# A change to a kernel

A Trainium2 kernel in raw Bass. Each change is traced through the code before it is run; then its result is given, and at the end why.

## The inputs

From the reference program:

~~~python
D_MODEL = 1024
BATCH = 1
SEQ = 512
DEPTH = 2
N_MIXERS = 3
N_A = len(range(0, DEPTH, N_MIXERS))
N_B = len(range(1, DEPTH, N_MIXERS))
N_C = len(range(2, DEPTH, N_MIXERS))
N_SUBLAYERS = 3
N_MOD = 3
CONV_WIDTH = 31
N_HEADS = 16
HEAD_DIM = D_MODEL // N_HEADS
Q_BLOCK = 128
POOL_WINDOWS = (2, 4, 8, 16)
POOL_GROUPS = len(POOL_WINDOWS)
POOL_GROUP_DIM = D_MODEL // POOL_GROUPS
D_FF = ((8 * D_MODEL // 3 + 127) // 128) * 128
EPS = 1e-6
kernel_name = "hybrid_conv_stickbreak_pool_macaron"
_drawn_inputs = setup_inputs
def setup_inputs(seed: int = 0) -> dict:
    key = jax.random.key(seed)
    ks = jax.random.split(key, 26)
    n = lambda k, shape, s: jax.random.normal(k, shape, jnp.float32) * s
    D, F, G = D_MODEL, D_FF, POOL_GROUP_DIM
    return {
        "x": n(ks[0], (BATCH, SEQ, D), 1.0),
        "c": n(ks[1], (BATCH, D), 1.0),
        "cond_w": n(ks[2], (D, D), D ** -0.5),
        "cond_b": n(ks[3], (D,), 0.02),
        "ada_w": n(ks[4], (DEPTH, D, N_SUBLAYERS * N_MOD * D), 0.1 * D ** -0.5),
        "ada_b": n(ks[5], (DEPTH, N_SUBLAYERS * N_MOD * D), 0.02),
        "norm_g": 1.0 + n(ks[6], (DEPTH, N_SUBLAYERS, D), 0.02),
        "ffn_w1": n(ks[7], (DEPTH, 2, D, F), D ** -0.5),
        "ffn_w3": n(ks[8], (DEPTH, 2, D, F), D ** -0.5),
        "ffn_w2": n(ks[9], (DEPTH, 2, F, D), F ** -0.5),
        "a_w_in": n(ks[10], (N_A, D, 2 * D), D ** -0.5),
        "a_b_in": n(ks[11], (N_A, 2 * D), 0.02),
        "a_dw": n(ks[12], (N_A, CONV_WIDTH, D), CONV_WIDTH ** -0.5),
        "a_dw_b": n(ks[13], (N_A, D), 0.02),
        "a_ln_g": 1.0 + n(ks[14], (N_A, D), 0.02),
        "a_ln_b": n(ks[15], (N_A, D), 0.02),
        "a_w_out": n(ks[16], (N_A, D, D), D ** -0.5),
        "a_b_out": n(ks[17], (N_A, D), 0.02),
        "b_w_qkv": n(ks[18], (N_B, D, 3 * D), D ** -0.5),
        "b_q_g": 1.0 + n(ks[19], (N_B, HEAD_DIM), 0.02),
        "b_k_g": 1.0 + n(ks[20], (N_B, HEAD_DIM), 0.02),
        "b_w_o": n(ks[21], (N_B, D, D), D ** -0.5),
        "p_w": n(ks[22], (N_C, POOL_GROUPS, G, G), G ** -0.5),
        "p_b": n(ks[23], (N_C, POOL_GROUPS, G), 0.02),
        "p_scale": 1.0 + n(ks[24], (N_C, D), 0.1),
    }
def setup_inputs(seed=0):
    import zlib
    import numpy as np
    out = dict(_drawn_inputs(seed))
    spreads = {}
    factors = {'cond_b': 8.0,
     'a_b_in': 4.394,
     'a_ln_g': 4.194,
     'a_ln_b': 4.71,
     'a_b_out': 2.816,
     'b_q_g': 8.0,
     'b_k_g': 22.63}
    for name, (base, spread) in spreads.items():
        noise = np.random.default_rng([zlib.crc32(name.encode()), seed]).standard_normal(out[name].shape)
        drawn = base * np.exp(spread * noise) if base else spread * noise
        out[name] = __import__('jax').numpy.asarray(drawn.astype(out[name].dtype))
    for name, factor in factors.items():
        out[name] = (out[name] * factor).astype(out[name].dtype)
    return out
~~~

## The kernel

This version passes the check below. Parts that the changes do not touch are left out, as marked.

~~~python
from contextlib import ExitStack
import numpy as np
import concourse.bass as bass
from concourse import mybir
F32 = mybir.dt.float32
F32R = mybir.dt.float32r
ALU = mybir.AluOpType
ACT = mybir.ActivationFunctionType
P = 128
S = 512
D = 1024
F = 2816
KD = D // P
# ... lines 14 to 23 stand in the diff
EXP_LN_SET = 6
NEG = -1.0e30
SLAB = KD * 2 * P
DOWN = HF * P
GW = 512
NFFN = 4
PIECE = [slice(512, 1280), slice(0, 512)]
QL = S + (S - P) + P + (S - 2 * P)
N_UP = [0, 50, 88, 142]
N_DOWN = [n + KF for n in N_UP]
N_CONV = N_DOWN[0] + 2 * KD
N_OUT = N_CONV + KD
N_QKV = N_DOWN[2] + 2 * KD
N_WO = N_QKV + 12
assert N_UP[1] == N_OUT + 4 and N_UP[2] == N_DOWN[1] + 2 * KD and N_UP[3] == N_WO + 4
# ... lines 39 to 51 left out
def trunk(nc, x_in, up_in, down_in, mix_in, ada_in, vec_in, dw_in, dwb_in, con_in, ind_in, sel_in, out):
    ctx = ExitStack()
    with ctx:
        def sb(name, shape, dt=F32):
            return ctx.enter_context(nc.sbuf_tensor(name, shape, dt))
        def sem(name):
            return ctx.enter_context(nc.semaphore(name))
# ... lines 59 to 62 left out
        with nc.sbuf_tensor("sq_tmp", [P, 2, S], F32) as sq_tmp:
            pass
        parts = sb("parts", [P, 2, S], F32R)
        ss = sb("ss", [P, S])
        ada_acc = sb("ada_acc", [P, GW])
        acc_hi, acc_lo = parts[:, 0, :], parts[:, 1, :]
        fac_hi, fac_lo = parts[:, 0, :], parts[:, 1, :]
        ident = sb("ident", [P, P])
        ones = sb("ones", [P, P])
        ones_r = sb("ones_r", [P, P], F32R)
        st_r = sb("st_r", [P, 4], F32R)
        vec = sb("vec", [P, NVEC])
        mods = sb("mods", [P, 2 * 9 * KD])
        e_pre = sb("e_pre", [P, KD])
        e_col = sb("e_col", [P, KD])
# ... lines 78 to 84 stand in the diff
        raw = [raw0, None]
        wsp = [w0, None]
        with ExitStack() as scope:
            def ov(name, shape, dt=F32):
                return scope.enter_context(nc.sbuf_tensor(name, shape, dt))
# ... lines 90 to 92 left out
            g_hi = ov("g_hi", [P, KF, S], F32R)
            g_lo = ov("g_lo", [P, KF, S], F32R)
# ... lines 95 to 97 left out
        with ExitStack() as scope:
# ... lines 99 to 102 left out
            v_sum = ov("v_sum", [P, S])
            prod = ov("prod", [P, KD, S])
            u_blk = ov("u_blk", [P, 2, 4, S + PBM - 1])
# ... lines 106 to 109 left out
        with ExitStack() as scope:
# ... lines 111 to 120 left out
            v_lo = ov("v_lo", [P, 4, D], F32R)
            con = ov("con", [P, 4, P], F32R)
        with ExitStack() as scope:
            ov("pad_d", [P, 3 * SLAB])
            sel = ov("sel", [32, KD, P], F32R)
            y = ov("y", [32, 4, S])
            y_hi = ov("y_hi", [32, S], F32R)
            y_lo = ov("y_lo", [32, S], F32R)
            sel_f = ov("sel_f", [32, KD, P])
            con_f = ov("con_f", [P, 4, P])
            ind = ov("ind", [P, KD, 32])
        ps = ctx.enter_context(nc.psum_tensor("ps", [P, 8, S], F32))
        pair = [[ps[:, 0, :], ps[:, 1, :]], [ps[:, 2, :], ps[:, 3, :]]]
        down_ps = [ps[:, 4, :], ps[:, 5, :]]
# ... lines 135 to 140 stand in the diff
        stage_s = [sem(f"stage_in{i}") for i in range(6)]
        raw_s = [sem("raw0_in"), sem("raw1_in")]
        ada_s = sem("ada_in")
        dw_s = sem("dw_in")
        con_s = sem("con_in")
# ... lines 146 to 149 left out
        slab_done = sem("slab_done")
        half_done = sem("half_done")
        ada_step = sem("ada_step")
        start_pe = sem("start_pe")
        acch_done = sem("acch_done")
        accl_done = sem("accl_done")
        ada_sum = sem("ada_sum")
        mod_done = sem("mod_done")
# ... lines 158 to 164 stand in the diff
        fac_step = sem("fac_step")
        facr_step = sem("facr_step")
        gs_done = sem("gs_done")
        gate_done = sem("gate_done")
# ... lines 169 to 181 left out
        u_done = sem("u_done")
        ublk_s = [sem(f"ublk_in{i}") for i in range(2)]
# ... lines 184 to 190 left out
        tapp_done = sem("tapp_done")
        v_done = sem("v_done")
        pad_done = sem("pad_done")
        vsum_step = sem("vsum_step")
        mean_done = sem("mean_done")
        vc_done = sem("vc_done")
# ... lines 197 to 226 left out
        def mod(layer, sub, which, i=0, n=KD):
            at = ((layer * 3 + sub) * 3 + which) * KD + i
            return mods[:, at:at + n]
        def f32(ap):
            return ap.bitcast(F32)
        def z_of(t, p):
            base = 3 * S * (t % 2)
# ... lines 234 to 245 stand in the diff
        def _(sp):
            def load(n, src, cols=SLAB):
                if n >= 2:
                    sp.wait_ge(lo_done, n - 1)
                sp.dma_start(raw[n % 2][:, 0:cols], src).then_inc(raw_s[n % 2], 16)
            def load_ada(a):
                sp.wait_ge(ada_step, 4 * a + (STEP0 - 48))
                sp.dma_start(ada_raw[:, :, :].rearrange("p k n -> p (k n)"), ada_in[a, :, :]).then_inc(ada_s, 16)
            def up_loads(j, i, ada):
                for s in range(2):
                    sp.wait_ge(lo_done, N_UP[j] + 2 * i + s + 1)
                    sp.dma_start(raw[s][:, :], up_in[KF * j + 2 * i + 2 + s, :, :]).then_inc(raw_s[s], 16)
                    if ada:
                        load_ada(2 * (Q_FFN[j] + i) + s)
            def ffn_loads(j):
# ... lines 261 to 271 left out
                for lo_i, hi_i in ((1, 7), (7, KD)) if j == 0 else ((1, KD),):
                    with sp.Fori(lo_i, hi_i) as i:
                        for s in range(2):
                            sp.wait_ge(lo_done, N_DOWN[j] + 2 * i - 1 + s)
# ... lines 276 to 279 left out
            sp.dma_start(vec[:, :], vec_in).then_inc(vec_s, 16)
            sp.dma_start(ident[:, :], con_in[:, 0, :]).then_inc(vec_s, 16)
            for a in range(12):
                g = a // 2 - 3
                if a >= 6:
                    sp.wait_ge(ada_step, sum(START_ROWS[:g]) + (START_ROWS[g] if a % 2 else 4))
                if a >= 6 and a % 2:
                    sp.wait_ge(start_pe, g + 1)
                sp.dma_start(stage[a % 6][:, :, :].rearrange("p k n -> p (k n)"), ada_in[a, :, :]) \
                    .then_inc(stage_s[a % 6], 16)
                if a == 5:
                    for i in range(2):
                        sp.dma_start(x[:, 4 * i:4 * i + 4, :], x_in[:, 4 * i:4 * i + 4, :]).then_inc(x_in_s[i], 16)
# ... lines 293 to 308 stand in the diff
            sp.dma_start(dw[:, :, :], dw_in).then_inc(dw_s, 16)
# ... lines 310 to 316 stand in the diff
                load(N_UP[1] + s, up_in[KF + s, :, :])
            ffn_loads(1)
            for s in range(2):
                load(N_UP[2] + s, up_in[2 * KF + s, :, :])
            ffn_loads(2)
            for s in range(12):
                load(N_QKV + s, mix_in[12 + s, :, :])
                if s == 1:
                    sp.wait_ge(x_done, 4 * KD)
                    sp.dma_start(con_f[:, :, :], con_in).then_inc(con_s, 16)
                    sp.dma_start(ind[:, :, :], ind_in).then_inc(con_s, 16)
                    sp.dma_start(sel_f[:, :, :], sel_in).then_inc(con_s, 16)
            load(N_WO, mix_in[24, :, :])
            sp.wait_ge(cum_done, 2 * HEADS)
# ... lines 331 to 335 left out
            for d in range(KD):
                sp.wait_ge(x_done, 5 * KD + d + 1)
                sp.dma_start(out[:, d, :], x[:, d, :]).then_inc(out_s, 16)
            sp.wait_ge(out_s, 16 * KD)
        @block.gpsimd
        def _(pool):
            pool.memset(eps_col, EPS).then_inc(ones_done, 1)
            pool.memset(ones[:, :], 1.0).then_inc(ones_done, 1)
            def squares(m, c):
                if c == 0 or c == KD - 1:
                    return
                pool.wait_ge(sq_done, KD * m + c + 1)
                if c > 1:
                    pool.wait_ge(ss_step, ss_steps(m) + c - 1)
                a = sq_tmp[:, 0, :] if c == 1 else ss[:, :]
                pool.tensor_tensor(ss[:, :], a, sq_tmp[:, c % 2, :], ALU.add).then_inc(ss_step, 1)
            def h_odds(m):
                for c in range(1, KD, 2):
                    pool.wait_ge(hhi_done, KD * m + c + 1)
                    pool.tensor_tensor(h_lo[:, c, :], t_buf(c), f32(h_hi[:, c, :]), ALU.subtract) \
                        .then_inc(h_odd_done, 1)
            def acc_lows(j, n):
                with pool.Fori(0, n) as i:
                    pool.wait_ge(acch_done, i + (N_SPLIT[j] + 1))
                    pool.tensor_tensor(acc_lo, ada_acc[:, :], f32(acc_hi), ALU.subtract).then_inc(accl_done, 1)
# ... lines 361 to 364 left out
            for c in range(KD):
                squares(1, c)
            h_odds(1)
            def v_add(c):
# ... lines 369 to 374 stand in the diff
            pool.wait_ge(dw_s, 32)
            def tap_matrices(c):
                if c >= 2:
                    pool.wait_ge(tapp_done, c - 1)
                n = 4 * PB[c]
                pool.tensor_tensor(
                    taps_w[:, c % 2, 0:n * 32].rearrange("p (t m) -> p t m", t=n),
# ... lines 382 to 399 stand in the diff
                h_odds(m)
                if m < 5:
                    acc_lows(m - 2, min(Q_BODIES[m - 2], 10))
            def sp_low(t):
# ... lines 404 to 406 left out
                pool.tensor_tensor(sp_lo[:, PIECE[0]], sp_abs[:, t % 2, PIECE[0]], f32(sp_hi[:, PIECE[0]]),
                                   ALU.subtract).then_inc(splo_b_done, 1)
            def a_low(t):
# ... lines 410 to 412 left out
                pool.tensor_tensor(a_lo[:, :], a_f[:, :], f32(a_hi[:, :]), ALU.subtract).then_inc(alo_done, 1)
# ... lines 414 to 422 left out
        def _(act):
            def hi(n, cols=SLAB):
                act.wait_ge(raw_s[n % 2], 16 * (n // 2 + 1))
                if n >= 2:
                    act.wait_ge(slab_done, n - 1)
# ... lines 428 to 436 stand in the diff
            def table():
# ... lines 438 to 443 stand in the diff
            def h_his(m, layer, sub):
                for c in range(KD):
                    act.wait_ge(t_done, KD * m + c + 1)
                    shift = mod(layer, sub, 0, c, 1)
# ... lines 448 to 453 left out
            def up_step(j, i, s, split=True, ada=False):
# ... lines 455 to 458 left out
                act.wait_ge(slab_done, n + 1)
                act.activation(act_tmp[:, s, :], pair[s][0], ACT.Silu).then_inc(silu_done, 1)
# ... lines 461 to 465 left out
            def ffn(j, m, nxt, last=False):
# ... lines 467 to 482 left out
                for d in range(KD):
# ... lines 484 to 488 left out
                    if not last:
                        square(m, d, x[:, d, :], x_done, KD * max(0, m - 2) + d + 1)
                if not last:
                    hi(nxt + 1)
            act.wait_ge(ones_done, 2)
            act.activation(st[:, 21:22], ones[:, 0:1], ACT.Silu)
            act.wait_ge(mod_done, 2)
            act.activation(e_col[:, :], e_pre[:, :], ACT.Silu).then_inc(e_done, 1)
            for c in range(KD):
                square(0, c, x[:, c, :], x_in_s[c // 4], 16)
            table()
            root(0)
            hi(N_UP[0])
            hi(N_UP[0] + 1)
            h_his(0, 0, 0)
# ... lines 504 to 515 stand in the diff
                if c >= 1:
# ... lines 517 to 526 stand in the diff
                act.activation(t_buf(c), t_buf(c), ACT.Silu, scale=vcol("ln_g", c),
                               bias=vcol("ln_b", c)).then_inc(yact_done, 1)
                act.wait_ge(yact_done, c + 1)
                act.activation(h_hi[:, c, :], t_buf(c), ACT.Copy).then_inc(hhi_done, 1)
            def out_steps(n0, m, nxt):
                for i in range(4):
                    if i < 2:
                        hi(n0 + i + 2)
                    elif i == 2:
                        hi(nxt)
                    for d in (2 * i, 2 * i + 1):
                        square(m, d, x[:, d, :], x_done, KD * (m - 2) + d + 1)
                hi(nxt + 1)
# ... lines 540 to 549 left out
            def y_root(g):
                act.wait_ge(yv_done, g + 1)
                act.activation(y[:, 1, :], y[:, 0, :], ACT.Sqrt).then_inc(ysq_done, 1)
            for s in range(12):
                if s < 11:
                    hi(N_QKV + s + 2)
                if s < 8:
                    for c in (2 * s, 2 * s + 1):
# ... lines 558 to 560 left out
                        act.activation(sq_tmp[:, c % 2, :], qk[:, c, :], ACT.Square).then_inc(qksq_done, 1)
                else:
                    act.wait_ge(slab_done, N_QKV + s + 1)
# ... lines 564 to 571 left out
            def o_high(t):
                act.wait_ge(av_done, t + 1)
                q = slice(HD * (t % 2), HD * (t % 2) + HD)
                act.activation(h_hi[q, t // 2, :], ps[q, 6 + t % 2, :], ACT.Copy).then_inc(ohi_done, 1)
# ... lines 576 to 584 left out
            for t in range(HEADS):
                if t == 0:
                    act.wait_ge(bc_done, 2 * KD)
                for p in range(2):
# ... lines 589 to 596 left out
                    act.activation(w, w, ACT.Ln, bias=ones[:, 0:1]).then_inc(ln_step, 1)
# ... lines 598 to 611 left out
        def _(dve):
            def lo(n, cols=SLAB):
                dve.wait_ge(hi_done, n + 1)
                dve.tensor_tensor(wsp[n % 2][:, 1, 0:cols], raw[n % 2][:, 0:cols], f32(wsp[n % 2][:, 0, 0:cols]), ALU.subtract) \
                    .then_inc(lo_done, 1)
            def ada_half(q, s, buf, acc, rows=4):
                for k in range(rows):
# ... lines 619 to 621 left out
                    if s == 0 and k == 0:
                        dve.tensor_scalar(acc, buf[:, k, :], w, None, ALU.mult).then_inc(ada_step, 1)
                    else:
                        dve.wait_ge(ada_step, a)
                        dve.scalar_tensor_tensor(out=acc, in0=buf[:, k, :], scalar=w, in1=acc, op0=ALU.mult,
                                                 op1=ALU.add).then_inc(ada_step, 1)
            def ada_take(q):
                dve.wait_ge(ada_sum, q + 1)
                if isinstance(q, int) and q < 2:
                    dst, b = e_pre[:, 4 * q:4 * q + 4], vcol("cond_b", 4 * q, 4)
                else:
# ... lines 633 to 642 stand in the diff
                dve.wait_ge(vec_step, 4 * m + 3)
                dve.scalar_tensor_tensor(out=y1, in0=y1, scalar=-0.5, in1=vv, op0=ALU.mult, op1=ALU.mult) \
                    .then_inc(vec_step, 1)
                dve.wait_ge(vec_step, 4 * m + 4)
                dve.scalar_tensor_tensor(out=sd, in0=y1, scalar=1.5, in1=y0, op0=ALU.add, op1=ALU.mult) \
# ... lines 648 to 650 left out
                for part in range(2):
                    if part == 1:
                        dve.tensor_tensor(y0, sd, f32(st_r[:, :]), ALU.subtract).then_inc(facr_step, 1)
                    dve.wait_ge(facr_step, 2 * m + part + 1)
                    dve.tensor_tensor(
# ... lines 656 to 658 left out
                        ALU.mult).then_inc(rdiag_done, 1)
            def h_lows(m, layer, sub):
                dve.wait_ge(mod_done, 2 + 18 * layer + 6 * sub + 4)
                dve.scalar_tensor_tensor(out=gs[:, :], in0=mod(layer, sub, 1), scalar=1.0,
                                         in1=vcol("norm_g", (3 * layer + sub) * KD, KD), op0=ALU.add,
                                         op1=ALU.mult).then_inc(gs_done, 1)
# ... lines 665 to 668 left out
                for c in range(0, KD, 2):
                    for b in (c, c + 1):
# ... lines 671 to 674 left out
                        dve.scalar_tensor_tensor(out=t_buf(b), in0=x[:, b, :], scalar=gs[:, b:b + 1],
                                                 in1=row, op0=ALU.mult, op1=ALU.mult).then_inc(t_done, 1)
# ... lines 677 to 680 left out
            def gate(layer, sub, k, factor_):
                dve.wait_ge(mod_done, 2 + 18 * layer + 6 * sub + 6)
                dve.tensor_scalar(gt[:, :], mod(layer, sub, 2), 1.0, factor_, ALU.add, ALU.mult).then_inc(gate_done, 1)
                dve.wait_ge(gate_done, k)
            def x_add(d, src):
                dve.scalar_tensor_tensor(out=x[:, d, :], in0=src, scalar=gt[:, d:d + 1], in1=x[:, d, :],
                                         op0=ALU.mult, op1=ALU.add).then_inc(x_done, 1)
            def up_step(j, i, s, ada, split=True, take=True):
# ... lines 689 to 691 left out
                dve.tensor_tensor(act_tmp[:, s, :], act_tmp[:, s, :], pair[s][1], ALU.mult).then_inc(g_full, 1)
# ... lines 693 to 742 left out
            dve.tensor_copy(ones_r[:, :], ones[:, :]).then_inc(ones_done, 1)
# ... lines 744 to 766 left out
            for b in range(2):
                last = dve.memset(u[:, b, 0:W - 1], 0.0)
                last.then_inc(pad_done, 1)
# ... lines 770 to 774 left out
            def taps(c, lo_t, hi_t):
                for t in range(lo_t, hi_t):
                    src = u[:, c % 2, t:t + S]
                    w = dw[:, c, t:t + 1]
                    dst = v[:, c, :] if t % 2 == 0 else v_odd[:, :]
                    if t == 0:
                        dve.tensor_scalar(dst, src, w, vcol("dw_b", c), ALU.mult, ALU.add).then_inc(tap_step, 1)
                    elif t >= 2:
                        if t == 3:
                            dve.wait_ge(tap_one, c + 1)
                        else:
                            dve.wait_ge(tap_step, tap_steps(c, max(2, t - 1)))
                        dve.scalar_tensor_tensor(out=dst, in0=src, scalar=w, in1=dst, op0=ALU.mult, op1=ALU.add) \
                            .then_inc(tap_step, 1)
            def combine(c):
# ... lines 790 to 795 stand in the diff
                    dve.wait_ge(ublk_s[c % 2], 256 * (c // 2))
                    dve.wait_ge(tap_one, c - 1)
                dve.scalar_tensor_tensor(out=u[:, c % 2, W - 1:], in0=pair[c % 2][0], scalar=vcol("b_in", c),
                                         in1=act_tmp[:, c % 2, :], op0=ALU.add, op1=ALU.mult).then_inc(u_done, 1)
                dve.wait_ge(u_done, c + 1)
# ... lines 801 to 836 stand in the diff
                    dve.tensor_tensor(h_lo[:, b, :], t_buf(b), f32(h_hi[:, b, :]), ALU.subtract) \
                        .then_inc(h_done, 1)
            gate(0, 1, 2, 1.0)
            dve.tensor_tensor(gb[:, :], gt[:, :], vcol("b_out", 0, KD), ALU.mult).then_inc(gb_done, 1)
            dve.wait_ge(gb_done, 1)
            for d in range(KD):
                dve.tensor_scalar(x[:, d, :], x[:, d, :], gb[:, d:d + 1], None, ALU.add).then_inc(bo_step, 1)
            dve.wait_ge(bo_step, KD)
            for i in range(4):
                if i < 2:
                    lo(N_OUT + i + 2)
                elif i == 2:
                    lo(N_UP[1])
                for b in range(2):
                    if b == 0 and i >= 1:
                        dve.wait_ge(half_done, i)
                    else:
                        dve.wait_ge(slab_done, N_OUT + i + 1)
# ... lines 855 to 866 left out
            def head_factors(g):
                dve.wait_ge(ind_done, KD * (g + 1))
                dve.tensor_scalar(y[:, 0, :], ps[0:32, 6 + g, :], 1.0 / HD, EPS, ALU.mult, ALU.add).then_inc(yv_done, 1)
# ... lines 870 to 872 left out
                dve.tensor_tensor(y[:, 3, :], y[:, 2, :], y[:, 2, :], ALU.mult).then_inc(yn_step, 1)
                dve.wait_ge(yn_step, 4 * g + 2)
                dve.scalar_tensor_tensor(out=y[:, 3, :], in0=y[:, 3, :], scalar=-0.5, in1=y[:, 0, :], op0=ALU.mult,
                                         op1=ALU.mult).then_inc(yn_step, 1)
                dve.wait_ge(yn_step, 4 * g + 3)
                dve.scalar_tensor_tensor(out=y[:, 3, :], in0=y[:, 3, :], scalar=1.5, in1=y[:, 2, :], op0=ALU.add,
                                         op1=ALU.mult).then_inc(yn_step, 1)
# ... lines 880 to 884 left out
                dve.tensor_tensor(y_lo[:, :], y[:, 3, :], f32(y_hi[:, :]), ALU.subtract).then_inc(y_done, 1)
# ... lines 886 to 889 left out
            for s in range(12):
# ... lines 891 to 895 left out
                else:
                    for b in range(2):
                        dve.wait_ge(vhi_done, 2 * (s - 8) + b + 1)
                        at = (slice(None), slice(2 * b, 2 * b + 2), slice(256 * (s - 8), 256 * (s - 7)))
# ... lines 900 to 965 left out
            for i in range(4):
                if i < 2:
                    lo(N_WO + i + 2)
                elif i == 2:
                    lo(N_UP[3])
                for b in range(2):
                    if b == 0 and i >= 1:
                        dve.wait_ge(half_done, 3 + i)
                    else:
                        dve.wait_ge(slab_done, N_WO + i + 1)
                    x_add(2 * i + b, pair[i % 2][b])
            h_lows(6, 1, 2)
            lo(N_UP[3] + 1)
            ffn(3, 6, 1, 2, None, last=True)
        @block.tensor
        def _(pe):
            def triple(dst, a_hi_, a_lo_, b_hi_, b_lo_, start, stop):
# ... lines 983 to 992 stand in the diff
                        for b in range(2):
                            last = triple(banks[b], w[:, 0, at[b]], w[:, 1, at[b]], h_hi[:, k, :], h_lo[:, k, :],
                                          k == 0, k == KD - 1)
                        continue
                    pe.wait_ge(hhi_done, KD * m + k + 1)
                    for b in range(2):
                        for part in range(2):
                            pe.matmul(banks[b], w[:, part, at[b]], h_hi[:, k, :], start=(k == 0 and part == 0),
                                      stop=False, skip_group_check=True)
                    if m == 2 or k % 2 == 0:
                        pe.wait_ge(h_done, h_parts(m) + (k if m == 2 else k // 2) + 1)
                    else:
                        pe.wait_ge(h_odd_done, h_odd_parts(m) + k // 2 + 1)
                    for b in range(2):
                        last = pe.matmul(banks[b], w[:, 0, at[b]], h_lo[:, k, :], start=False, stop=(k == KD - 1),
                                         skip_group_check=True)
                return last
            def two_chunks_in_turn(slot, banks):
                w = wsp[slot]
                for b in range(2):
                    for k in range(KD):
                        at = slice((2 * k + b) * P, (2 * k + b + 1) * P)
                        last = triple(banks[b], w[:, 0, at], w[:, 1, at], h_hi[:, k, :], h_lo[:, k, :],
                                      k == 0, k == KD - 1)
                    last.then_inc((half_done, slab_done)[b], 1)
            def stats(m):
                sums(m)
                spread(m)
            def sums(m):
# ... lines 1022 to 1038 stand in the diff
                pe.wait_ge(rdiag_done, 2 * m + 2)
                pe.matmul(row, ones_r[:, :], fac_lo, start=False, stop=True).then_inc(row_done, 1)
            def ada_reduce(q, acc):
                pe.wait_ge(ada_step, 8 * q + (STEP0 - 40))
                for c in range(4):
                    last = pe.matmul(ada_ps[:, 2 * c:2 * c + 1], acc[:, c * P:(c + 1) * P], ones[:, 0:1], start=True, stop=True)
                last.then_inc(ada_sum, 1)
            def ada_reduce_split(n):
                pe.wait_ge(accl_done, n)
                for c in range(4):
                    at = slice(c * P, (c + 1) * P)
                    pe.matmul(ada_ps[:, 2 * c:2 * c + 2], acc_hi[:, at], ones_r[:, 0:2], start=True, stop=False)
                    last = pe.matmul(ada_ps[:, 2 * c:2 * c + 2], acc_lo[:, at], ones_r[:, 0:2], start=False, stop=True)
                last.then_inc(ada_sum, 1)
            def start_group(q, between=None):
# ... lines 1054 to 1059 left out
                for c in range(4):
                    for k in range(START_ROWS[q] - 4, 4):
                        b = e_col[:, 4 + k:5 + k] if q >= 2 else vcol("c", 4 + k)
                        last = pe.matmul(ada_ps[:, 2 * c:2 * c + 1], w[:, k, c * P:(c + 1) * P], b,
                                         start=(c == 0 and k == START_ROWS[q] - 4), stop=False, skip_group_check=True)
                last.then_inc(start_pe, 1)
# ... lines 1066 to 1068 left out
                for c in range(4):
                    last = pe.matmul(ada_ps[:, 2 * c:2 * c + 1], act_tmp[:, q % 2, c * P:(c + 1) * P], ones[:, 0:1],
                                     start=False, stop=True, skip_group_check=True)
                last.then_inc(ada_sum, 1)
            def up_step(j, i, s, m, ada):
                pe.wait_ge(lo_done, N_UP[j] + 2 * i + s + 1)
                reduce_ = (lambda: ada_reduce_split(N_SPLIT[j] + i)) if ada and s == 1 else None
                two_chunks(s, pair[s], m, reduce_).then_inc(slab_done, 1)
            def ffn(j, m):
# ... lines 1078 to 1088 left out
                with pe.Fori(0, KD // 2) as i:
                    for s in range(2):
                        for half in range(2):
# ... lines 1092 to 1094 left out
                            for k in range(HF):
                                at = slice(k * P, (k + 1) * P)
                                f = HF * half + k
                                last = triple(down_ps[s], w[:, 0, at], w[:, 1, at], g_hi[:, f, :], g_lo[:, f, :],
                                              f == 0, f == KF - 1)
                            last.then_inc(slab_done, 1)
# ... lines 1101 to 1109 left out
            start_group(4)
            start_group(5, lambda: spread(0))
            ffn(0, 0)
            stats(1)
            def conv_in(c):
# ... lines 1115 to 1121 stand in the diff
                if c >= 2:
                    pe.wait_ge(v_done, c - 1)
                for t in range(PB[c]):
                    for g in range(4):
                        at = (g * PB[c] + t) * 32
                        last = pe.matmul(ps[32 * g:32 * g + 32, 4 + c % 2, :], taps_w[:, c % 2, at:at + 32],
                                         u_blk[:, c % 2, g, t:t + S], start=(t == 0), stop=(t == PB[c] - 1),
                                         skip_group_check=True)
                last.then_inc(tapp_done, 1)
            for c in range(KD):
# ... lines 1132 to 1143 stand in the diff
                    pe.wait_ge(x_done, KD + 2 * (i - 1))
                if i == 0:
                    two_chunks(0, pair[0], 2).then_inc(slab_done, 1)
                else:
                    two_chunks_in_turn(i % 2, pair[i % 2])
            stats(3)
            ffn(1, 3)
            stats(4)
            ffn(2, 4)
            stats(5)
            def head_sums(c):
                pe.wait_ge(con_s, 48)
                pe.wait_ge(qksq_done, c + 1)
                pe.matmul(ps[0:32, 6 + c // KD, :], ind[:, c % KD, :], sq_tmp[:, c % 2, :], start=(c % KD == 0),
# ... lines 1158 to 1165 left out
            for s in range(12):
                n = N_QKV + s
                pe.wait_ge(lo_done, n + 1)
                if s < 8:
                    two_chunks(s % 2, pair[s % 2], 5 if s == 0 else None).then_inc(slab_done, 1)
                else:
                    w = wsp[s % 2]
                    for c in range(4):
                        dst = pair[s % 2][c // 2][:, 256 * (c % 2):256 * (c % 2) + 256]
                        for k in range(KD):
                            at = slice(2 * P * k, 2 * P * (k + 1))
                            cols = slice(P * c, P * (c + 1))
                            last = triple(dst, h_hi[:, k, cols], h_lo[:, k, cols], w[:, 0, at], w[:, 1, at],
                                          k == 0, k == KD - 1)
                    last.then_inc(slab_done, 1)
# ... lines 1181 to 1189 left out
            def logits(t):
# ... lines 1191 to 1199 left out
                for p, blocks in enumerate(((1, 3, 2), (0,))):
# ... lines 1201 to 1205 left out
                    for c in blocks:
                        keys = slice(P * c, P * (c + 1))
                        seen = slice(P * c, S)
                        last = triple(zps[:, span(base, c, P * c)], qk_s[rows, c2 % 2, 2, keys],
# ... lines 1210 to 1212 left out
            def suffix(t):
                base = 3 * S * (t % 2)
                for p, blocks in enumerate(((1, 2, 3), (0,))):
                    for part in (sp_hi, sp_lo):
# ... lines 1217 to 1220 left out
                        for c in blocks:
                            for later in range(c, 4):
                                last = pe.matmul(zps[:, span(base, c, P * later)],
# ... lines 1224 to 1227 left out
            def values(t):
# ... lines 1229 to 1234 left out
                for c in range(4):
                    last = triple(ps[:, 6 + t % 2, P * c:S], v_hi[:, c, cols], v_lo[:, c, cols],
# ... lines 1237 to 1249 left out
            for k in range(KD):
# ... lines 1251 to 1253 left out
                for b in range(2):
                    at = slice((2 * k + b) * P, (2 * k + b + 1) * P)
                    last = triple(pair[0][b], wsp[0][:, 0, at], wsp[0][:, 1, at], h_hi[:, k, :], h_lo[:, k, :],
# ... lines 1257 to 1311 left out
~~~

## The check

Each version is built for the chip and then run in the instruction-level simulator with its race detector on. The run must end, and the outputs must be finite and agree with the reference within bounds. A version can fail by a data race, a semaphore race, a deadlock, NaN or inf, wrong values, a read of memory that it has not written, or a refusal by the build. The simulator fills memory that was never written with NaN and refuses most reads of bytes that still belong to an earlier tile.

## Change 1, to the kernel above

~~~diff
--- before.py
+++ after.py
@@ -14,10 +14,12 @@
 KF = F // P
 HF = KF // 2
 W = 31
-PB = [3] * 6 + [4, 7]
+PB = [5] * KD
 TV = [W - 4 * b for b in PB]
 PB_AT = [4 * sum(PB[:c]) for c in range(KD)]
 PBM = max(PB)
+PIVOT = 4
+CENTRED = {5: (0, 1, 2), 6: (3, 4, 5), 7: (6,)}
 HEADS = 16
 HD = D // HEADS
 EPS = 1e-6
@@ -78,7 +80,7 @@
         gs = sb("gs", [P, KD])
         gb = sb("gb", [P, KD])
         gt = sb("gt", [P, KD])
-        st = sb("st", [P, 24])
+        st = sb("st", [P, 32])
         eps_col = st[:, 22:23]
         raw0 = sb("raw0", [P, SLAB])
         w0 = sb("w0", [P, 2, SLAB], F32R)
@@ -135,6 +137,10 @@
         row = ps[:, 6, :]
         ada_ps = ps[:, 7, 0:8]
         mean_row = ps[:, 7, :]
+        pivot_row = ps[:, 6, :]
+        ln_sq, ln_sum = ps[:, 4, 0:4], ps[:, 4, 4:8]
+        pivot_ps = ps[:, 7, 0:4]
+        pivot_col, off_sq = st[:, 24:28], st[:, 28:32]
         zps = ps[:, :, :].rearrange("p b s -> p (b s)")
         x_in_s = [sem(f"x_in{i}") for i in range(2)]
         vec_s = sem("vec_in")
@@ -158,7 +164,11 @@
         e_done = sem("e_done")
         sq_done = sem("sq_done")
         ss_step = sem("ss_step")
-        lns_step = sem("lns_step")
+        pivot_done = sem("pivot_done")
+        pivot_kept = sem("pivot_kept")
+        cen_done = sem("cen_done")
+        lnsum_done = sem("lnsum_done")
+        off_step = sem("off_step")
         stat_done = sem("stat_done")
         vec_step = sem("vec_step")
         sqrt_done = sem("sqrt_done")
@@ -234,12 +244,22 @@
             return zps[:, base + PIECE[p].start:base + PIECE[p].stop]
         def spread_bank(b):
             return down_ps[b % 2] if b < KD or b >= 14 else ps[:, 6 + b % 2, :]
+        def restack(queue, c, groups):
+            queue.wait_ge(u_done, c + 1)
+            if c >= 2:
+                queue.wait_ge(tapp_done, c - 1)
+            n = S + PB[c] - 1
+            for g in groups:
+                for j in range(4):
+                    at = TV[c] + PB[c] * j
+                    queue.dma_start(u_blk[32 * j:32 * j + 32, c % 2, g, 0:n],
+                                    u[32 * g:32 * g + 32, c % 2, at:at + n]).then_inc(ublk_s[c % 2], 16)
         def h_parts(m):
             return 4 * m + (4 if m > 2 else 0)
         def h_odd_parts(m):
             return 4 * m - (4 if m > 2 else 0)
         def ss_steps(m):
-            return 6 * m - (3 if m > 2 else 0)
+            return 6 * m
         def t_buf(c):
             return (sq_tmp if c % 4 >= 2 else act_tmp)[:, c % 2, :]
         @block.sync
@@ -293,16 +313,6 @@
             for s in range(2):
                 load(N_UP[0] + s, up_in[s, :, :])
             ffn_loads(0)
-            def restack(c):
-                sp.wait_ge(u_done, c + 1)
-                if c >= 2:
-                    sp.wait_ge(tapp_done, c - 1)
-                n = S + PB[c] - 1
-                for g in range(4):
-                    for j in range(4):
-                        at = TV[c] + PB[c] * j
-                        sp.dma_start(u_blk[32 * j:32 * j + 32, c % 2, g, 0:n],
-                                     u[32 * g:32 * g + 32, c % 2, at:at + n]).then_inc(ublk_s[c % 2], 16)
             for c in range(2):
                 load(N_CONV + c, mix_in[c, :, :])
             sp.wait_ge(x_done, KD)
@@ -310,7 +320,7 @@
             sp.dma_start(dw_blk[:, :], dwb_in).then_inc(dw_s, 16)
             for c in range(KD):
                 load(N_CONV + c + 2, mix_in[c + 2, :, :])
-                restack(c)
+                restack(sp, c, (0, 1))
             for i in range(2, 4):
                 load(N_OUT + i, mix_in[8 + i, :, :])
             for s in range(2):
@@ -369,6 +379,8 @@
                 pool.wait_ge(v_done, c + 1)
                 if c > 1:
                     pool.wait_ge(vsum_step, c - 1)
+                if c == PIVOT:
+                    pool.wait_ge(pivot_done, 1)
                 a = v[:, 0, :] if c == 1 else v_sum[:, :]
                 pool.tensor_tensor(v_sum[:, :], a, v[:, c, :], ALU.add).then_inc(vsum_step, 1)
             pool.wait_ge(eye_done, 4)
@@ -382,18 +394,22 @@
                     eye_blk[:, :].rearrange("p (t m) -> p t m", t=1).broadcast_to((P, n, 32)),
                     dw_blk[:, PB_AT[c]:PB_AT[c] + n].rearrange("p (t m) -> p t m", m=1).broadcast_to((P, n, 32)),
                     ALU.mult).then_inc(tapw_done, 1)
+            def distance_add(c):
+                pool.wait_ge(sq_done, KD * 2 + c + 1)
+                if c > 1:
+                    pool.wait_ge(ss_step, ss_steps(2) + c - 1)
+                a = prod[:, 0, :] if c == 1 else ss[:, :]
+                pool.tensor_tensor(ss[:, :], a, prod[:, c, :], ALU.add).then_inc(ss_step, 1)
             tap_matrices(0)
             for c in range(KD):
                 if c + 1 < KD:
                     tap_matrices(c + 1)
                 if c >= 2:
                     v_add(c - 1)
-            for c in range(1, 4):
-                pool.wait_ge(sq_done, KD * 2 + c + 1)
-                if c > 1:
-                    pool.wait_ge(ss_step, ss_steps(2) + c - 1)
-                a = prod[:, 0, :] if c == 1 else ss[:, :]
-                pool.tensor_tensor(ss[:, :], a, prod[:, c, :], ALU.add).then_inc(ss_step, 1)
+                for b in CENTRED.get(c - 1, ()):
+                    if b >= 1:
+                        distance_add(b)
+            distance_add(KD - 2)
             for m in range(3, 6):
                 for c in range(KD):
                     squares(m, c)
@@ -428,9 +444,6 @@
                 act.activation(wsp[n % 2][:, 0, 0:cols], raw[n % 2][:, 0:cols], ACT.Copy).then_inc(hi_done, 1)
             def square(m, c, src, ready, value):
                 act.wait_ge(ready, value)
-                if m == 2:
-                    act.activation(prod[:, c, :], src, ACT.Square).then_inc(sq_done, 1)
-                    return
                 if c >= 2:
                     act.wait_ge(ss_step, ss_steps(m) + max(1, c - 2))
                 act.activation(sq_tmp[:, c % 2, :], src, ACT.Square).then_inc(sq_done, 1)
@@ -438,6 +451,10 @@
                 act.wait_ge(ones_done, 2)
                 act.activation(st[:, 20:21], ones[:, 0:1], ACT.Sqrt)
             def root(m):
+                if m == 2:
+                    act.wait_ge(vec_step, 4 * m + 1)
+                    act.activation(st[:, 4:8], st[:, 0:4], ACT.Sqrt).then_inc(sqrt_done, 1)
+                    return
                 act.wait_ge(stat_done, m + 1)
                 act.activation(st[:, 4:8], row[:, 0:4], ACT.Sqrt, bias=eps_col, scale=1.0 / D) \
                     .then_inc(sqrt_done, 1)
@@ -504,12 +521,13 @@
             ffn(0, 1, N_CONV)
             root(1)
             h_his(1, 0, 1)
+            def distance(c):
+                act.wait_ge(cen_done, c + 1)
+                act.activation(prod[:, c, :], prod[:, c, :], ACT.Square).then_inc(sq_done, 1)
             for c in range(KD):
                 act.wait_ge(slab_done, N_CONV + c + 1)
                 act.activation(act_tmp[:, c % 2, :], pair[c % 2][1], ACT.Sigmoid, bias=vcol("b_in", KD + c)) \
                     .then_inc(sig_done, 1)
-                if c < KD - 1:
-                    hi(N_CONV + c + 2)
                 if c == 0:
                     act.wait_ge(dw_s, 32)
                     act.wait_ge(pad_done, 3)
@@ -517,10 +535,13 @@
                     act.wait_ge(vodd_done, c)
                 act.wait_ge(u_done, c + 1)
                 act.activation(v_odd[:, :], u[:, c % 2, 1:1 + S], ACT.Copy, scale=dw[:, c, 1:2]).then_inc(tap_one, 1)
-            hi(N_OUT + 1)
-            for c in range(KD):
-                square(2, c, v[:, c, :], vc_done, c + 1)
+                restack(act, c, (2, 3))
+                hi(N_CONV + c + 2)
+                for b in CENTRED.get(c - 1, ()):
+                    distance(b)
+            distance(KD - 2)
             table()
+            distance(KD - 1)
             root(2)
             for c in range(KD):
                 act.wait_ge(t_done, KD * 2 + c + 1)
@@ -633,10 +654,21 @@
                     dst = mods[:, :].rearrange("p (g n) -> p g n", n=4)[:, q - 2, :]
                     b = vcol("ada_b", 0, 144).rearrange("p (g n) -> p g n", n=4)[:, q - 2, :]
                 dve.tensor_tensor(dst, ada_ps.rearrange("p (n b) -> p n b", b=2)[:, :, 0], b, ALU.add).then_inc(mod_done, 1)
+            def centre(c):
+                dve.scalar_tensor_tensor(out=v[:, c, :], in0=mean_row, scalar=-1.0 / D, in1=v[:, c, :], op0=ALU.mult,
+                                         op1=ALU.add).then_inc(vc_done, 1)
             def factor(m):
                 vv, sd, y0, y1 = st[:, 0:4], st[:, 4:8], st[:, 8:12], st[:, 16:20]
-                dve.wait_ge(sqrt_done, m + 1)
-                dve.tensor_scalar(vv, row[:, 0:4], 1.0 / D, EPS, ALU.mult, ALU.add).then_inc(vec_step, 1)
+                if m == 2:
+                    dve.wait_ge(stat_done, m + 1)
+                    dve.wait_ge(off_step, 3)
+                    dve.scalar_tensor_tensor(out=vv, in0=ln_sq, scalar=1.0 / D, in1=off_sq, op0=ALU.mult,
+                                             op1=ALU.subtract).then_inc(vec_step, 1)
+                    centre(2)
+                    dve.wait_ge(sqrt_done, m + 1)
+                else:
+                    dve.wait_ge(sqrt_done, m + 1)
+                    dve.tensor_scalar(vv, row[:, 0:4], 1.0 / D, EPS, ALU.mult, ALU.add).then_inc(vec_step, 1)
                 dve.reciprocal(y0, sd).then_inc(vec_step, 1)
                 dve.wait_ge(vec_step, 4 * m + 2)
                 dve.tensor_tensor(y1, y0, y0, ALU.mult).then_inc(vec_step, 1)
@@ -790,6 +822,11 @@
                 dve.wait_ge(tapp_done, c + 1)
                 dve.wait_ge(vodd_done, c + 1)
                 dve.tensor_tensor(v[:, c, :], v[:, c, :], down_ps[c % 2], ALU.add).then_inc(v_done, 1)
+            def from_pivot(c):
+                dve.wait_ge(pivot_done, 1)
+                dve.wait_ge(v_done, c + 1)
+                dve.scalar_tensor_tensor(out=prod[:, c, :], in0=pivot_row, scalar=-1.0 / (PIVOT * P), in1=v[:, c, :],
+                                         op0=ALU.mult, op1=ALU.add).then_inc(cen_done, 1)
             for c in range(KD):
                 dve.wait_ge(sig_done, c + 1)
                 if c >= 2:
@@ -801,36 +838,45 @@
                 taps(c, 0, 1)
                 if c < KD - 1:
                     lo(N_CONV + c + 2)
-                taps(c, 1, min(TV[c], 13))
-                if 1 <= c < KD - 1:
+                taps(c, 1, 5)
+                if c >= 1:
                     combine(c - 1)
-                taps(c, min(TV[c], 13), TV[c])
+                if c == 5:
+                    dve.wait_ge(pivot_done, 1)
+                    dve.tensor_copy(pivot_col, pivot_ps).then_inc(pivot_kept, 1)
+                for b in CENTRED.get(c, ()):
+                    from_pivot(b)
+                taps(c, 5, TV[c])
                 dve.wait_ge(tap_step, tap_steps(c, TV[c]))
                 dve.wait_ge(tap_one, c + 1)
                 dve.tensor_tensor(v[:, c, :], v[:, c, :], v_odd[:, :], ALU.add).then_inc(vodd_done, 1)
-            combine(KD - 2)
+            lo(N_OUT + 1)
             combine(KD - 1)
+            from_pivot(KD - 1)
             dve.wait_ge(mean_done, 1)
-            for c in range(KD):
-                dve.scalar_tensor_tensor(out=v[:, c, :], in0=mean_row, scalar=-1.0 / D, in1=v[:, c, :], op0=ALU.mult,
-                                         op1=ALU.add).then_inc(vc_done, 1)
-            dve.wait_ge(sq_done, KD * 2 + 6)
-            dve.tensor_tensor(prod[:, 4, :], prod[:, 4, :], prod[:, 5, :], ALU.add).then_inc(lns_step, 1)
-            dve.wait_ge(sq_done, KD * 2 + 8)
-            dve.tensor_tensor(prod[:, 6, :], prod[:, 6, :], prod[:, 7, :], ALU.add).then_inc(lns_step, 1)
-            dve.wait_ge(lns_step, 2)
-            dve.tensor_tensor(prod[:, 4, :], prod[:, 4, :], prod[:, 6, :], ALU.add).then_inc(lns_step, 1)
-            dve.wait_ge(lns_step, 3)
-            dve.wait_ge(ss_step, ss_steps(2) + 3)
-            dve.tensor_tensor(prod[:, 4, :], prod[:, 4, :], ss[:, :], ALU.add).then_inc(lns_step, 1)
-            lo(N_OUT + 1)
+            centre(0)
+            centre(1)
+            dve.wait_ge(lnsum_done, 1)
+            dve.wait_ge(pivot_kept, 1)
+            dve.scalar_tensor_tensor(out=off_sq, in0=pivot_col, scalar=-D / (PIVOT * P), in1=ln_sum, op0=ALU.mult,
+                                     op1=ALU.add).then_inc(off_step, 1)
+            dve.wait_ge(off_step, 1)
+            dve.scalar_tensor_tensor(out=off_sq, in0=off_sq, scalar=1.0 / D ** 2, in1=off_sq, op0=ALU.mult,
+                                     op1=ALU.mult).then_inc(off_step, 1)
+            dve.wait_ge(off_step, 2)
+            dve.tensor_scalar(off_sq, off_sq, EPS, None, ALU.subtract).then_inc(off_step, 1)
             factor(2)
+            centre(3)
+            centre(4)
             dve.wait_ge(row_done, 3)
             for c in range(KD + 1):
                 if c < KD:
                     if c >= 4:
                         dve.wait_ge(h_done, h_parts(2) + c - 3)
+                    dve.wait_ge(vc_done, c + 1)
                     dve.tensor_tensor(t_buf(c), v[:, c, :], row, ALU.mult).then_inc(t_done, 1)
+                if c + 5 < KD:
+                    centre(c + 5)
                 if c >= 1:
                     b = c - 1
                     dve.wait_ge(hhi_done, KD * 2 + b + 1)
@@ -983,10 +1029,10 @@
                 pe.matmul(dst, a_hi_, b_hi_, start=start, stop=False, skip_group_check=True)
                 pe.matmul(dst, a_hi_, b_lo_, start=False, stop=False, skip_group_check=True)
                 return pe.matmul(dst, a_lo_, b_hi_, start=False, stop=stop, skip_group_check=True)
-            def two_chunks(slot, banks, m=None, between=None):
+            def two_chunks(slot, banks, m=None, between=None, at_k=2):
                 w = wsp[slot]
                 for k in range(KD):
-                    if k == 2 and between:
+                    if k == at_k and between:
                         between()
                     at = [slice((2 * k + b) * P, (2 * k + b + 1) * P) for b in range(2)]
                     if m is None:
@@ -1022,17 +1068,13 @@
                 def add(src, first, sem_):
                     for c in range(4):
                         last = pe.matmul(row[:, c:c + 1], src[:, c * P:(c + 1) * P], ones[:, 0:1],
-                                         start=(first and c == 0), stop=(not first or m == 2), skip_group_check=True)
+                                         start=(first and c == 0), stop=not first, skip_group_check=True)
                     if sem_ is not None:
                         last.then_inc(sem_, 1)
-                if m == 2:
-                    pe.wait_ge(lns_step, 4)
-                    add(prod[:, 4, :], True, stat_done)
-                else:
-                    pe.wait_ge(ss_step, ss_steps(m) + 6)
-                    add(ss, True, None)
-                    pe.wait_ge(sq_done, KD * m + KD)
-                    add(sq_tmp[:, 1, :], False, stat_done)
+                pe.wait_ge(ss_step, ss_steps(m) + 6)
+                add(ss, True, None)
+                pe.wait_ge(sq_done, KD * m + KD)
+                add(sq_tmp[:, 1, :], False, stat_done)
             def spread(m):
                 pe.wait_ge(rdiag_done, 2 * m + 1)
                 pe.matmul(row, ones_r[:, :], fac_hi, start=True, stop=False)
@@ -1115,7 +1157,17 @@
                 pe.wait_ge(lo_done, N_CONV + c + 1)
                 if c >= 2:
                     pe.wait_ge(u_done, c - 1)
-                two_chunks(c % 2, pair[c % 2], 1 if c == 0 else None).then_inc(slab_done, 1)
+                two_chunks(c % 2, pair[c % 2], 1 if c == 0 else None, pivot if c == PIVOT + 1 else None, 4) \
+                    .then_inc(slab_done, 1)
+            def token_sums(dst, src, start, stop):
+                for b in range(4):
+                    last = pe.matmul(dst[:, b:b + 1], src[:, b * P:(b + 1) * P], ones[:, 0:1],
+                                     start=(start and b == 0), stop=stop, skip_group_check=True)
+                return last
+            def pivot():
+                pe.wait_ge(vsum_step, PIVOT - 1)
+                pe.matmul(pivot_row, ones[:, :], v_sum[:, :], start=True, stop=True)
+                token_sums(pivot_ps, v_sum, True, True).then_inc(pivot_done, 1)
             def conv_taps(c):
                 pe.wait_ge(tapw_done, c + 1)
                 pe.wait_ge(ublk_s[c % 2], 256 * (c // 2 + 1))
@@ -1132,12 +1184,19 @@
                 conv_in(c)
                 if c >= 1:
                     conv_taps(c - 1)
+            pe.wait_ge(vsum_step, KD - 2)
+            pe.wait_ge(pivot_kept, 1)
+            pe.matmul(mean_row, ones[:, :], v_sum[:, :], start=True, stop=False)
+            token_sums(ln_sum, v_sum, True, False)
             conv_taps(KD - 1)
-            pe.wait_ge(vsum_step, KD - 2)
-            pe.matmul(mean_row, ones[:, :], v_sum[:, :], start=True, stop=False)
+            pe.wait_ge(ss_step, ss_steps(2) + 6)
+            token_sums(ln_sq, ss, False, False)
             pe.wait_ge(v_done, KD)
             pe.matmul(mean_row, ones[:, :], v[:, KD - 1, :], start=False, stop=True).then_inc(mean_done, 1)
-            stats(2)
+            token_sums(ln_sum, v[:, KD - 1, :], False, True).then_inc(lnsum_done, 1)
+            pe.wait_ge(sq_done, KD * 2 + KD)
+            token_sums(ln_sq, prod[:, KD - 1, :], False, True).then_inc(stat_done, 1)
+            spread(2)
             for i in range(4):
                 pe.wait_ge(lo_done, N_OUT + i + 1)
                 if i >= 2:
~~~

### Trace

1. The hunks, in order.
 - Constants: `PB = [5] * KD`, so TV = 11 and PBM = 5 (was 7); `PIVOT = 4`; `CENTRED`.
 - `st` grows from 24 to 32 columns.
 - Aliases: `pivot_row` is bank 6, `pivot_ps` is bank 7 columns 0:4, `ln_sq` and `ln_sum` are bank 4 columns 0:4 and 4:8, `pivot_col` and `off_sq` are `st` 24:32.
 - Semaphores: `lns_step` goes; `pivot_done`, `pivot_kept`, `cen_done`, `lnsum_done`, `off_step` come.
 - `restack` is shared by two queues; `ss_steps(m)` = 6m.
 - SP: restacks groups 0 and 1 only.
 - Pool: `v_add(4)` waits for `pivot_done`; `distance_add` 1 to 6.
 - ACT: squares `prod` in place, restacks groups 2 and 3, moves `hi`, and `root(2)` reads `st`.
 - DVE: `centre`, `from_pivot`, new `factor(2)`, tap split at 5.
 - PE: `pivot` at k = 4 of `conv_in(5)`; `token_sums`; new tail and `spread(2)`.

2. Tap geometry. `at = 11 + 5*j` has maximum 26, and n = 512 + 4 = 516, so the end is 542 = W - 1 + S. `u_blk` has S + PBM - 1 = 516 columns. TV + 4·5 = 31 taps. `st` costs 32 bytes a partition more, while `u_blk` shrinks by 2·4·2·4 = 64 bytes. The sizes of `dw_blk` and its input stand in lines left out.

3. Do two queues on `ublk_s` make a semaphore race? Each c adds 2 queues · 2 groups · 4 · 16 = 256. PE waits for `256 * (c // 2 + 1)`. The next DMAs on the same semaphore (c+2) wait for `tapp_done, c - 1`, which `conv_taps(c)` of the old round gives after its own wait. Only the full count is ever waited for, with both halves in it. DVE waits for `256 * (c // 2)` before rewriting `u`. Closed.

4. Does the moved `hi` deadlock? At c, DVE issues `u_done`, tap 0, then `lo(N_CONV + c + 2)`. ACT's matching `hi` needs `vodd_done` c, `u_done` c+1 and `tapp_done` c-1. The last is `conv_taps(c-2)`, issued after `conv_in(c-1)`, whose `lo` was done at iteration c-3. For c = 2 it is `conv_taps(0)`, whose DMAs were issued at c = 0. At c = 7, `hi(N_OUT+1)` needs slab N_CONV+8 (`conv_in(7)`) and its load, which needs `lo_done` N_CONV+8, reached when DVE does `lo(N_CONV+7)` at c = 5. `lo(N_OUT+1)` then follows on DVE. No cycle.

5. Pivot. `vsum_step` 3 means v0 to v3 are summed. `v_add(3)` stands in Pool's trip c = 4, behind `tap_matrices(5)`, which needs `tapp_done` 4 = `conv_taps(3)`, issued before `conv_in(5)`. v3 comes from `combine(3)` in DVE trip 4. So the wait inside `conv_in(5)` is met. `v_add(4)` waits for `pivot_done`, so `v_sum` is stable. Bank 6 was last read by DVE in `h_lows(1)`, before `combine(3)`. The bank 7 read `tensor_copy(pivot_col, pivot_ps)` is closed against the later `mean_row` write by PE's `wait_ge(pivot_kept, 1)`.

6. Distances. `from_pivot` runs 0,1,2 at c = 5; 3,4,5 at c = 6; 6 at c = 7; then 7. ACT follows at 6, 7, after the loop, and after `table()`. `cen_done` and `sq_done` are both in order: 17 to 24. Pool adds 1,2 at trip 6, 3,4,5 at trip 7, then 6: six steps, 12 to 18. PE waits for 18, and m = 3 starts from `ss_steps(3)` = 18. PE's wait for `vsum_step` 6 before `conv_taps(7)` needs `v_add(6)`, hence `combine(6)`, which needs `conv_taps(6)`, not `conv_taps(7)`. Pool reaches it after distances 1 and 2, already supplied. Closed.

7. Accumulation bits in bank 4. `token_sums(ln_sum, v_sum, True, False)` starts at column 4. The Trainium skill's PSUM page says a first matmul clears the bits of its whole bank in the quadrants written, and not the data. Columns 5 to 7, and later `ln_sq` columns 0 to 3, find clear bits and overwrite. `conv_taps(7)` goes to bank 4 + 1 = 5, so it clears nothing here. The last bank 4 contents were read by `combine(6)`, ordered through `v_done` 7 and `vsum_step` 6. Values are sound.

8. Arithmetic. The pivot mean divides by 4·128 = 512. `ln_sum - 2·pivot_col` is D·(mean − pivot). Squared and divided by D², less EPS, then subtracted from `ln_sq`/D, it gives variance + EPS. Each instruction has at most one PSUM tensor input. `vec_step` reaches 9 with `vv`, `root(2)` waits for 9, and `reciprocal` waits for `sqrt_done` 3. All three `off_step` links are waited for.

9. Who touches bank 4 at the tail? PE, after `lnsum_done`:
`pe.wait_ge(sq_done, KD * 2 + KD)`, then `token_sums(ln_sq, prod[:, KD - 1, :], False, True)`, a write to bank 4 on all 128 partitions. DVE:
`dve.wait_ge(lnsum_done, 1)`, `dve.wait_ge(pivot_kept, 1)`, then an instruction with `in1=ln_sum`, a read of bank 4 on all partitions. Does anything put the read before the write? `sq_done` 24 is `distance(7)` on ACT, which needs `cen_done` 8 from `from_pivot(7)`. That instruction precedes DVE's `mean_done` wait, so 24 may be reached before DVE reads. Does anything put the write before the read? On DVE `stat_done` is awaited only in `factor(2)`, after the three `off_step` instructions. So the two are unordered in both directions.

10. Do disjoint columns save it? The skill's PSUM page says a TensorE write and a VectorE read in one bank and quadrant collide at disjoint columns too, with an error and wrong reads, and that guarding must be by bank. The timing is near: after `v_done` 8 PE runs the mean matmul and four small sums, then goes straight to `ln_sq`, while DVE runs `from_pivot(7)`, `centre(0)` and `centre(1)` and then reads. No semaphore separates them. The finding stands.

11. Remaining places. `centre(7)` rewrites v7 after `lnsum_done`, PE's last read of it. The centres read bank 7 while `spread(2)` writes bank 6. `spread(2)` waits for `rdiag_done`, which follows all DVE reads of `pivot_row`. Trips of the final loop wait for `vc_done, c + 1`, with `centre(c + 5)` issued five trips ahead. Clean.

12. Weighing. Counts, values and progress close. One fault is left: PE's last `ln_sq` sums and DVE's read of `ln_sum` share bank 4 with no order. Bytes do not overlap, so the doubt is whether the detector judges by bank or by byte, and by order or by time. The forecast is a data race of the bank-conflict kind.

Verdict before the run: it fails with a data race (chance of passing: 40 in 100).

### Result

The version failed with a data race.

~~~text
PsumBankConflict: PSUM bank conflict (core 0): DVE READ(ps) and the earlier PE WRITE(ps) both use PSUM bank 4, partitions 0-31, and nothing orders them: the earlier instruction is PE instruction #2327 and engine DVE is only synchronized with PE instructions through #2323.
Prior Instruction I-5700 :  PE Matmult out=[dt.float32@ps_set+2051:[[4096, 128], [1, 1]]] in=[dt.float32@ones_set:[[128, 128], [1, 1]], dt.float32@prod_set+3968:[[4096, 128], [1, 128]]] start_tensor_calc=False stop_tensor_calc=True tile_size=(128, 128) tile_position=(0, 0)  update:S[stat_done]++1
Current Instruction I-3240 : DVE TensorScalarPtr wait:S[pivot_kept]>=1 out=[dt.float32@st_set+28:[[32, 128], [1, 4]]] in=[dt.float32@st_set+24:[[32, 128], [1, 4]], -2, dt.float32@ps_set+2052:[[4096, 128], [1, 4]]] op0=AluOpType.mult reverse0=False op1=AluOpType.add reverse1=False apply_transpose=False is_tensor_scalar_addr=False is_scalar_tensor_tensor=True is_tensor_tensor_scan=False negate_second_output=False  update:S[off_step]++1
  Fil
~~~

## Trying a fix

Step 9 found it and step 10 settled its doubt. Prior I-5700, PE #2327, is the last `ln_sq` sum, updating `stat_done`; current I-3240 is DVE's read through `in1=ln_sum`. DVE's knowledge stops at PE #2323, short of that write. The message is cut after "Fil".

~~~diff
--- before.py
+++ after.py
@@ -858,4 +858,5 @@
             centre(1)
             dve.wait_ge(lnsum_done, 1)
+            dve.wait_ge(stat_done, 3)
             dve.wait_ge(pivot_kept, 1)
             dve.scalar_tensor_tensor(out=off_sq, in0=pivot_col, scalar=-D / (PIVOT * P), in1=ln_sum, op0=ALU.mult,
~~~

`stat_done` reaches 3 on the final PE write to bank 4, so DVE's `ln_sum` read follows every such write. Progress holds: PE's wait for `sq_done` 24 needs `distance(7)`, and that needs `from_pivot(7)`, already issued on DVE. `spread(2)` writes bank 6, not 4. The same count is awaited again in `factor(2)`, harmlessly. What remains is a hidden fault in the later centring or in left-out lines; the printed order there closes. Chance of passing: 86 in 100.

The patched version passed the check.

The run confirms that the added wait clears the message and that the check then passes; the patched version was not run on a chip. It cures the fault and gives up an overlap: the `off_step` arithmetic can no longer run beside the last square and `ln_sq` sums. `pe.wait_ge(off_step, 1)` before those sums would be another place (not run). "Final PE write to bank 4" holds for this tail alone: `down_ps[0]` uses the bank again in `ffn(1)`.

## Why change 1 failed

The rule is the skill's PSUM page's: a TensorE write and a VectorE read must be ordered by bank and quadrant, whatever columns they name. Before the change the sums of m = 2 stood in `row` alone. ACT's `root` waited for their last matmul, and DVE's `factor` waited for `root`. A chip could be harmed too (not run): such an overlap raises `PSUM_COLLISION` and can return wrong data.

The trace in hindsight. The trace's forecast was right. Steps 9 and 10 decided it, with the pair and the bank rule. One false phrase is in step 10: PE "goes straight to `ln_sq`"; in fact `pe.wait_ge(sq_done, KD * 2 + KD)` stands between, which step 9 itself quotes, though it orders nothing against the DVE read. Step 6 gives 17 to 24 for `cen_done` as well as for `sq_done`; `cen_done` counts 1 to 8, as `act.wait_ge(cen_done, c + 1)` shows, and its order holds all the same. The other counts recompute: 542, 64 bytes, `ss_step` 12 to 18, `vec_step` 9. The result settles the doubt of step 12: the checker judges by bank and by order. The patched version keeps both sums in one bank and passes, so the missing order was the fault, not the sharing. Step 5's last bank 6 read in `h_lows(1)` and step 11's `rdiag_done` order lean on lines partly left out.

To carry over. When a change packs two small PSUM accumulators into the same quadrants of one bank, see that each engine read of the one is ordered against every TensorE write to the other: without an order between them, by a semaphore or a chain of them, disjoint columns do not help.
